# A change to a kernel

A Trainium2 kernel in raw Bass. Each change is traced through the code before it is run; then its result is given, and at the end why.

## The inputs

From the reference program:

~~~python
D_MODEL = 1024
BATCH = 1
SEQ = 256
DEPTH = 1
CHUNK = 64
N_META = 16
Q_BLOCK = 128
EPS = 1e-6
GLA_HEADS = 4
GLA_DK = 64
GLA_DV = 128
GLA_GATE_RANK = 16
GLA_TAU = 16.0
GLA_QK = GLA_HEADS * GLA_DK
GLA_VW = GLA_HEADS * GLA_DV
MLA_HEADS = 4
MLA_Q_RANK = 256
MLA_KV_RANK = 128
MLA_NOPE = 128
MLA_ROPE = 64
MLA_V = 128
MLA_OUT = MLA_HEADS * MLA_V
ROPE_BASE = 10000.0
D_MIX = GLA_VW + MLA_OUT
IN_WIDTHS = (GLA_QK, GLA_QK, GLA_VW, GLA_VW, GLA_GATE_RANK, MLA_Q_RANK, MLA_KV_RANK, MLA_ROPE)
D_IN = sum(IN_WIDTHS)
N_GROUPS = 8
EXPERTS_PER_GROUP = 8
N_EXPERTS = N_GROUPS * EXPERTS_PER_GROUP
TOP_K = 2
D_EXPERT = 512
MOE_BLOCK = 128
DEPTH_2 = 2
N_MEM = 256
N_MIXERS = 2
D_MIX_2 = D_MODEL
XA_HEADS = 4
XA_HEAD_DIM = D_MODEL // 16
D_XA = XA_HEADS * XA_HEAD_DIM
D_TOK = D_MIX_2 - D_XA
CONV_WIDTH = 3
ML_HEADS = 4
ML_HEAD_DIM = D_TOK // ML_HEADS
ML_CHUNK = 64
QK_CONV_WIDTH = 4
D_FF = 256 * int(math.ceil(8 * D_MODEL / 3 / 256))
LN_EPS = 1e-5
def setup_inputs(seed=0):
    out = dict(first_inputs(seed))
    for name, value in second_inputs(seed + 1).items():
        if name != "x":
            out[name + "_2"] = value
    return out
def setup_inputs(seed=0):
    import zlib
    import numpy as np
    out = dict(_drawn_inputs(seed))
    spreads = {}
    factors = {'gla_out_norm': 17.936,
     'mla_q_norm': 5.203,
     'mla_kv_norm': 6.314,
     'router_group_b': 33.719,
     'router_expert_b': 21.985,
     'head_norm_g_2': 29.938,
     'gla_b_a': 3.688,
     'ffn_norm': 7.242}
    for name, (base, spread) in spreads.items():
        noise = np.random.default_rng([zlib.crc32(name.encode()), seed]).standard_normal(out[name].shape)
        drawn = base * np.exp(spread * noise) if base else spread * noise
        out[name] = __import__('jax').numpy.asarray(drawn.astype(out[name].dtype))
    for name, factor in factors.items():
        out[name] = (out[name] * factor).astype(out[name].dtype)
    return out
~~~

## The kernel

This version passes the check below. Parts that the changes do not touch are left out, as marked.

~~~python
import numpy as np
from contextlib import ExitStack
import concourse.bass as bass
from concourse import mybir
F32 = mybir.dt.float32
I32 = mybir.dt.int32
ALU = mybir.AluOpType
ACT = mybir.ActivationFunctionType
AX = mybir.AxisListType
P = 128
D = 1024
KD = D // P
S = 256
TT = S // P
META = 16
L = S + META
CH = 64
# ... lines 18 to 20 left out
BIG = 1e30
GH, DK, DV = 4, 64, 128
RANK, TAU = 16, 16.0
MH, NOPE, ROPE, MV = 4, 128, 64, 128
# ... lines 25 to 28 left out
NG, EG, NE, DE = 8, 8, 64, 512
SLOT = 32
FAR = 65536.0
QUAD = P // SLOT
ASSIGN = S * 2
QUADS = NE // QUAD
RANKS = S // SLOT
OVER_BLOCKS = ASSIGN // (SLOT + 1)
OVER_QUADS = -(-OVER_BLOCKS // QUAD)
OVER_AT = QUADS // 2
SLOTS = 8
XCHUNKS = 3 * NE
XH, XD = 4, 64
NM = 256
TOK = 768
HH, HD = 4, 192
# ... lines 45 to 65 left out
def mid(ap, n):
    return ap.unsqueeze(2).broadcast_to([ap.shape[0], ap.shape[1], n])
def rep(ap, n):
    return ap.unsqueeze(1).broadcast_to([ap.shape[0], n, ap.shape[1]])
# ... lines 70 to 81 left out
MLA = counts("kn0", "kn1", "rope", "qn", "vv", "vvm", "s0", "s1", "s2", "s3", "pt0", "pt1", "o")
ROUTE = counts("h0", "h1", "t0", "t1", "logits", "rank", "be")
A_PROJ = counts("al", "kr", "sqkv", "sqql", "k0", "k1", "q", "v0", "v1", "vm")
# ... lines 85 to 90 left out
class Front:
    def __init__(self, K, M, E, Y):
        self.K, self.M, self.E, self.Y, self.nc, self.ps, self.dram = K, M, E, Y, K.nc, K.ps, K.dram
        sem = K.sem
        self.ld = {n: sem("f_ld_" + n) for n in ("x0", "x1", "meta", "small", "params", "a", "lat", "k", "q", "v", "r", "out", "mem", "kv")}
        self.made, self.shown, self.masked = sem("f_made"), sem("f_shown"), sem("f_masked")
        self.turned, self.proj, self.gla, self.mla, self.mem, self.route = (
            sem("f_" + n) for n in ("turned", "proj", "gla", "mla", "mem", "route"))
        self.a_norm, self.a_proj, self.a_gla, self.a_mla, self.a_mem, self.a_route = (
            sem("f_a_" + n) for n in ("norm", "proj", "gla", "mla", "mem", "route"))
        self.v_u, self.v_ut, self.v_gla, self.v_mla, self.v_route = (sem("f_v_" + n) for n in ("u", "ut", "gla", "mla", "route"))
    def sync(self, sp):
        K, M, Y, ld, dram = self.K, self.M, self.Y, self.ld, self.dram
# ... lines 104 to 109 left out
        sp.dma_start(M.Wa[:, :, 0:ROPE], w_in[:, :, C_KR:C_KR + ROPE]).then_inc(ld["a"], 16)
        sp.dma_start(M.Wa[:, :, ROPE:ROPE + RANK], w_in[:, :, C_A:C_A + RANK]).then_inc(ld["a"], 16)
        sp.dma_start(M.Wlat[:, :, :], w_in[:, :, C_QL:C_QL + QR + KVR]).then_inc(ld["lat"], 16)
        sp.dma_start(M.Wk[:, :, :], w_in[:, :, C_K:C_K + GH * DK]).then_inc(ld["k"], 16)
        sp.dma_start(M.Wq[:, :, :], w_in[:, :, C_Q:C_Q + GH * DK]).then_inc(ld["q"], 16)
        sp.dma_start(M.Wv[:, :, :], w_in[:, :, C_V:C_V + GH * DV]).then_inc(ld["v"], 16)
# ... lines 116 to 128 left out
        sp.dma_start(M.Wr[:, :, :], w_in[:, :, C_R:C_R + GH * DV]).then_inc(ld["r"], 16)
# ... lines 130 to 135 left out
        sp.dma_start(Y.mem[:, :, :], dram["mem_2"][0].rearrange("(t p) d -> p t d", p=P)).then_inc(ld["mem"], 16)
        sp.dma_start(K.wout[:, :, :], dram["w_out"][0].rearrange("(k p) n -> p k n", p=P)).then_inc(ld["out"], 16)
        sp.wait_ge(self.proj, PROJ["r"])
        sp.wait_ge(self.v_gla, V_GLA["ke"])
        sp.wait_ge(self.a_gla, A_GLA["dec"])
# ... lines 141 to 147 stand in the diff
                sp.wait_ge(self.route, ROUTE["h1"])
            if c == 6:
                sp.wait_ge(self.v_route, V_ROUTE["gexp"])
# ... lines 151 to 158 stand in the diff
        uS = M.uT
        us = M.uT[:, :, META:L]
        def group(o, lhs, rhs):
            for k in range(KD):
                i = pe.matmul(o, lhs(k), rhs(k), start=(k == 0), stop=(k == KD - 1))
            return i
        pe.wait_ge(self.made, 1)
# ... lines 166 to 181 left out
        group(ps[0:ROPE + RANK, 5, 0:L], lambda k: M.Wa[:, k, :], lambda k: uS[:, k, :]).then_inc(self.proj, 1)
        pe.wait_ge(ld["lat"], 16)
        group(ps[:, 6, 0:L], lambda k: M.Wlat[:, k, QR:QR + KVR], lambda k: uS[:, k, :]).then_inc(self.proj, 1)
        for m in range(2):
            i = group(ps[:, 7, m * S:(m + 1) * S], lambda k: M.Wlat[:, k, m * P:(m + 1) * P], lambda k: us[:, k, :])
        i.then_inc(self.proj, 1)
        pe.wait_ge(ld["small"], 80)
        pe.wait_ge(self.a_proj, A_PROJ["al"])
        for pair in range(2):
            i = pe.matmul(ps[:, pair, 0:L], M.wa2[:, pair * P:(pair + 1) * P], M.alT[:, :], start=True, stop=True)
        i.then_inc(self.proj, 1)
        pe.wait_ge(ld["k"], 16)
        group(ps[:, 2, 0:L], lambda k: M.Wk[:, k, 0:P], lambda k: uS[:, k, :]).then_inc(self.proj, 1)
        pe.wait_ge(self.made, 2)
        pe.wait_ge(self.a_proj, A_PROJ["sqkv"])
        pe.matmul(ps[:, 4, 0:L], M.inv128[:, :], M.sqkv[:, :], start=True, stop=True).then_inc(self.proj, 1)
        pe.wait_ge(self.a_proj, A_PROJ["sqql"])
        for m in range(2):
            i = pe.matmul(ps[:, 5, 0:S], M.inv256[:, :], M.sqql[:, m, :], start=(m == 0), stop=(m == 1))
        i.then_inc(self.proj, 1)
        group(ps[:, 3, 0:L], lambda k: M.Wk[:, k, P:2 * P], lambda k: uS[:, k, :]).then_inc(self.proj, 1)
        pe.wait_ge(ld["q"], 16)
        pe.wait_ge(self.v_gla, V_GLA["x"])
        for pair in range(2):
            i = group(ps[:, 0, pair * S:(pair + 1) * S], lambda k: M.Wq[:, k, pair * P:(pair + 1) * P], lambda k: us[:, k, :])
# ... lines 207 to 220 stand in the diff
                for k in range(2):
                    i = pe.matmul(ps[:, b, pair * S:(pair + 1) * S], w[:, k, 2 * pair:2 * pair + 2, :].rearrange("p h n -> p (h n)"),
                                  M.qlT[:, k, :], start=(k == 0), stop=(k == 1))
        i.then_inc(self.mla, 1)
        for k in range(KD):
            j = k % 4
            i = pe.matmul(ps[32 * j:32 * (j + 1), 3, :], uS[:, k, 0:32], M.Wv[:, k, :], start=(k < 4), stop=(k >= 4))
        i.then_inc(self.proj, 1)
        pe.wait_ge(self.a_mla, A_MLA["kn0"])
        for hh in range(MH):
# ... lines 231 to 233 left out
        i.then_inc(self.mla, 1)
# ... lines 235 to 238 left out
        i.then_inc(self.mla, 1)
        pe.wait_ge(self.a_proj, A_PROJ["v1"])
        pe.matmul(ps[0:META, 2, :], M.kvT[:, 0:META], wv, start=True, stop=True).then_inc(self.mla, 1)
        pe.wait_ge(self.v_gla, V_GLA["ke"])
        pe.wait_ge(self.a_proj, A_PROJ["vm"])
        pe.wait_ge(self.v_mla, V_MLA["qr"])
# ... lines 245 to 256 left out
        pe.wait_ge(ld["mem"], 16)
        for t in range(TT):
            pe.wait_ge(self.a_mla, A_MLA["qn"] if t == 0 else A_MLA["vv"])
            for k in range(KD):
                i = pe.transpose(ps[:, 4 + 2 * t + k // 4, (k % 4) * P:(k % 4 + 1) * P], Y.mem[:, t, k * P:(k + 1) * P], K.ident[:, :])
            i.then_inc(self.mem, 1)
        pe.wait_ge(ld["r"], 16)
        for n in range(2):
# ... lines 265 to 267 left out
            i.then_inc(self.proj, 1)
        pe.wait_ge(self.a_gla, A_GLA["kem"])
        for n, (b, lo) in enumerate(((3, 0), (3, S), (0, 0), (0, S))):
            for hh in range(GH):
                pair, par = divmod(hh, 2)
# ... lines 273 to 279 left out
            i.then_inc(self.gla, 1)
        def scores(qt, bank, n):
            for hh in range(MH):
                b, lo = bank(hh)
# ... lines 284 to 294 stand in the diff
        scores(1, lambda hh: ((1, 2, 4, 5)[hh], 0), L)
        def keys(x):
            if x == 0:
                pe.wait_ge(ld["kv"], 32)
            group(ps[:, 0, x * NM:(x + 1) * NM], lambda k: Y.wkv0[:, k, x * P:(x + 1) * P], lambda k: Y.memT[:, k, :]).then_inc(self.mem, 1)
        def values(x):
            group(ps[:, 1, x * 256:(x + 1) * 256], lambda k: Y.memT[:, k, x * P:(x + 1) * P], lambda k: Y.wkv0[:, k, 256:512])\
                .then_inc(self.mem, 1)
        pe.wait_ge(self.masked, 2)
        pe.wait_ge(self.v_gla, V_GLA["st3"])
        for t in range(TT):
            for hh in range(GH):
                pair, par = divmod(hh, 2)
# ... lines 308 to 313 left out
        for qt in range(TT):
            pe.wait_ge(self.v_mla, V_MLA["p0"] if qt == 0 else V_MLA["p1"])
# ... lines 316 to 320 left out
            i.then_inc(self.mla, 1)
        for n in range(2):
            pe.wait_ge(self.a_gla, A_GLA["sq"])
            pe.wait_ge(self.v_mla, V_MLA["p1"])
# ... lines 325 to 329 left out
        for hh in range(MH):
# ... lines 331 to 335 left out
        i.then_inc(self.mla, 1)
# ... lines 337 to 349 left out
            i.then_inc(self.route, 1)
        keys(0)
        for t in range(TT):
            pe.wait_ge(self.v_route, V_ROUTE["u0"] + t)
# ... lines 354 to 380 stand in the diff
                    i = pe.matmul(ps[:, 7, x * 256:(x + 1) * 256], Y.memT[:, k, x * P:(x + 1) * P], Y.wv1[:, k, :],
                                  start=(k == 0), stop=(k == KD - 1))
        i.then_inc(self.mem, 1)
    def blocks(self, pe):
        K, M, ps = self.K, self.M, self.ps
        pe.wait_ge(self.v_route, V_ROUTE["cmp"])
        pe.matmul(ps[0:1, 7, 0:OVER_QUADS * QUAD], K.ones[0:NE, 0:1], M.cmp[:, :], start=True, stop=True).then_inc(self.route, 1)
    def scalar(self, a):
        K, M, Y, ps, ld, dram = self.K, self.M, self.Y, self.ps, self.ld, self.dram
        def copy(dst, src, sem, **kw):
            a.activation(dst, src, ACT.Copy, **kw).then_inc(sem, 1)
# ... lines 392 to 404 left out
        root(M.rsM[:, :], M.ssM[:, :], META).then_inc(self.a_norm, 1)
# ... lines 406 to 411 left out
        a.wait_ge(self.proj, PROJ["a"])
        copy(M.alT[:, :], ps[ROPE:ROPE + RANK, 5, 0:L], self.a_proj)
        copy(M.krS[:, :], ps[0:ROPE, 5, 0:L], self.a_proj)
        a.wait_ge(self.proj, PROJ["kv"])
        a.activation(M.sqkv[:, :], ps[:, 6, 0:L], ACT.Square).then_inc(self.a_proj, 1)
        a.wait_ge(self.proj, PROJ["ql"])
        a.activation(M.sqql[:, :, :], ps[:, 7, :].rearrange("p (m t) -> p m t", m=2), ACT.Square).then_inc(self.a_proj, 1)
        a.wait_ge(self.proj, PROJ["okv"])
        root(M.rk[:, :], ps[:, 4, 0:L], P).then_inc(self.a_mla, 1)
        a.wait_ge(self.proj, PROJ["oql"])
        root(M.rq[:, :], ps[:, 5, 0:S], P).then_inc(self.a_mla, 1)
# ... lines 423 to 425 left out
        for pair in range(2):
            a.wait_ge(self.proj, PROJ["k0"] if pair == 0 else PROJ["k1"])
# ... lines 428 to 432 left out
        a.activation(M.dec[:, :, 1:NCH + 1], M.gb[:, :, META + CH - 1:L:CH], ACT.Exp, scale=1.0 / TAU).then_inc(self.a_gla, 1)
        a.wait_ge(self.proj, PROJ["q"])
# ... lines 435 to 451 left out
        a.wait_ge(self.made, 3)
# ... lines 453 to 459 left out
        for t in range(TT):
            a.wait_ge(self.mem, t + 1)
            for b in range(2):
                copy(Y.memT[:, 4 * b:4 * b + 4, t * P:(t + 1) * P], ps[:, 4 + 2 * t + b, :].rearrange("p (k n) -> p k n", k=4), self.a_mem)
        for n in range(2):
            a.wait_ge(self.proj, PROJ["r0"] + n)
            a.activation(M.rg[:, 2 * n:2 * n + 2, :], ps[:, 4 + n, :].rearrange("p (h t) -> p h t", h=2), ACT.Silu).then_inc(self.a_gla, 1)
        a.activation(M.warm[:, :], K.eps[:, 0:1], ACT.Exp)
        for qt in range(TT):
            for hh in range(MH):
                n = qt * MH + hh
                if hh % 2 == 0:
                    a.wait_ge(self.v_mla, V_MLA["m0"] + n // 2)
# ... lines 473 to 478 left out
        a.wait_ge(self.mla, MLA["pt0"])
        copy(M.pTa[:, :, 0:P], ps[:, 6, :].rearrange("p (h t) -> p h t", h=MH), self.a_mla)
        copy(M.pTm[:, :, 0:P], ps[0:META, 7, :].rearrange("p (h t) -> p h t", h=MH), self.a_mla)
        a.wait_ge(self.mla, MLA["pt1"])
# ... lines 483 to 491 left out
        a.wait_ge(self.mla, MLA["o"])
# ... lines 493 to 497 left out
        a.wait_ge(self.mem, 4)
        for par in range(2):
            a.activation(K.memk[:, 0, par::2, :], ps[64 * par:64 * (par + 1), 0, :].rearrange("p (m t) -> p m t", m=2), ACT.Copy)
        a.wait_ge(self.v_route, V_ROUTE["gexp"])
        a.activation(M.ge8[:, :, :], M.ge8[:, :, :], ACT.Exp).then_inc(self.a_route, 1)
        a.wait_ge(self.v_route, V_ROUTE["dexp"])
# ... lines 504 to 518 stand in the diff
    def vector(self, v):
        K, M, ps, ld = self.K, self.M, self.ps, self.ld
        c = lambda i: K.vc(v, i)
        G8 = lambda ap, n: ap.unsqueeze(2).broadcast_to([P, TT, n])
        natural = lambda t, b: ps[:, 2 * t + b, :].rearrange("p (k n) -> p k n", k=4)
# ... lines 524 to 535 left out
        for t in range(TT):
            for b in range(2):
                v.wait_ge(self.turned, 2 * t + b + 1)
                v.tensor_tensor(M.uT[:, 4 * b:4 * b + 4, META + t * P:META + (t + 1) * P], natural(t, b),
                                mid(M.mixg[:, 4 * b:4 * b + 4], P), ALU.mult).then_inc(self.v_ut, 1)
        v.wait_ge(self.turned, 5)
        v.tensor_tensor(M.uT[:, :, 0:META], ps[:, 4, 0:KD * META].rearrange("p (k n) -> p k n", k=KD),
                        mid(M.mixg[:, :], META), ALU.mult).then_inc(self.v_ut, 1)
        x, e, l, b = M.gx, M.ge, M.gl, M.gb
        v.wait_ge(self.proj, PROJ["gate"])
        v.wait_ge(self.made, 2)
# ... lines 547 to 549 left out
        v.wait_ge(self.v_gla, V_GLA["x"])
        v.scalar_tensor_tensor(out=e[:, :, :], in0=x[:, :, :], scalar=-1.0, in1=x[:, :, :], op0=ALU.mult, op1=ALU.min).then_inc(self.v_gla, 1)
        v.wait_ge(ld["params"], 16 * N_PARAMS)
        v.wait_ge(self.a_proj, A_PROJ["kr"])
        HR = ROPE // 2
# ... lines 555 to 562 stand in the diff
        v.wait_ge(self.a_mla, A_MLA["rq"])
        c(v.reciprocal(M.rq[:, :], M.rq[:, :]))
        for m in range(2):
            i = v.scalar_tensor_tensor(out=M.qlT[:, m, :], in0=ps[:, 7, m * S:(m + 1) * S], scalar=M.qg[:, m:m + 1], in1=M.rq[:, :],
                                       op0=ALU.mult, op1=ALU.mult)
        i.then_inc(self.v_mla, 1)
# ... lines 569 to 573 left out
        v.wait_ge(self.a_proj, A_PROJ["k1"])
        v.wait_ge(self.v_mla, V_MLA["ql"])
        c(v.tensor_tensor(M.ke[:, :, :], M.kT[:, :, :], l[:, :, :], ALU.mult))
        v.tensor_copy(M.kem[:, :, :, 0:META], M.ke[:, :, 0:META].unsqueeze(2).broadcast_to([P, 2, 4, META]))
        v.wait_ge(self.a_proj, A_PROJ["q"])
        for par in range(2):
            r = slice(64 * par, 64 * (par + 1))
            i = v.tensor_tensor(M.qz[r, :, par, :], M.qT[r, :, :], e[r, :, META:L], ALU.mult)
# ... lines 582 to 590 stand in the diff
            v.wait_ge(self.gla, GLA["u1"] if n < 2 else GLA["u3"])
            if n:
                c(v.tensor_tensor(M.st[:, n, :, :], M.st[:, n - 1, :, :], u(n), ALU.add))
                i = v.tensor_tensor(M.st[:, n, :, :], M.st[:, n, :, :], mid(M.dec[:, :, n], DV), ALU.mult)
            else:
                i = v.tensor_tensor(M.st[:, n, :, :], u(n), mid(M.dec[:, :, n], DV), ALU.mult)
            i.then_inc(self.v_gla, 1)
            v.wait_ge(self.v_gla, V_GLA["st0"] + n)
        def highest(n, src):
            v.wait_ge(self.mla, MLA["s0"] + n)
            c(v.tensor_reduce(M.mx[:, 2 * n:2 * n + 2], src, AX.X, ALU.max))
            v.tensor_scalar(M.mx[:, 2 * n:2 * n + 2], M.mx[:, 2 * n:2 * n + 2], -SCALE, None, ALU.mult).then_inc(self.v_mla, 1)
        def normal(qt):
            n = MH * qt
            w = META + P if qt == 0 else L
            v.wait_ge(self.a_mla, A_MLA["p0"] + n + MH - 1)
# ... lines 607 to 609 left out
            i.then_inc(self.v_mla, 1)
# ... lines 611 to 635 left out
        for t in range(TT):
            v.wait_ge(self.route, ROUTE["t0"] + t)
# ... lines 638 to 647 left out
        v.tensor_tensor(M.ge8[:, :, :], gl, G8(M.t0[:, :], NG), ALU.subtract).then_inc(self.v_route, 1)
# ... lines 649 to 662 left out
        v.tensor_tensor(M.ee[:, :], M.m2[:, :], M.m1[:, :], ALU.subtract).then_inc(self.v_route, 1)
# ... lines 664 to 668 left out
        v.tensor_tensor(M.hot[:, :, :], M.x1[:, :, :], M.x2[:, :, :], ALU.add).then_inc(self.v_route, 1)
# ... lines 670 to 684 left out
    def marked(self, v, pos, slot):
        K, M = self.K, self.M
        at = [M.gtm[:, 0:2 * TT * NE // (RANKS - 1) + 1, :].rearrange("p e r -> p (e r)")[:, n * TT * NE:(n + 1) * TT * NE]
              .rearrange("p (t e) -> p t e", t=TT) for n in range(2)]
        for n, mark in enumerate((M.x1, M.x2)):
            i = v.tensor_tensor(at[n], mark[:, :, :], pos[:, :, :], ALU.mult)
        K.vc(v, i)
        for n in range(2):
            i = v.tensor_reduce(slot[:, n, :], at[n], AX.X, ALU.add)
        K.vc(v, i)
# ... lines 695 to 701 stand in the diff
        v.tensor_copy(K.table[:, OVER_QUADS * QUAD:OVER_QUADS * QUAD + 1], M.ends[0:1, NE - 1:NE])
        c(v.scalar_tensor_tensor(out=M.nb[:, :], in0=M.nb[:, :], scalar=float(SLOT), in1=M.off[:, :], op0=ALU.mult, op1=ALU.add))
        c(v.scalar_tensor_tensor(out=M.e64[:, :, :], in0=M.hot[:, :, :], scalar=1.0 / FAR, in1=rep(M.nb[:, :], TT), op0=ALU.mult, op1=ALU.mult))
        c(v.tensor_tensor(M.pos[:, :, :], M.pos[:, :, :], M.e64[:, :, :], ALU.add))
        self.marked(v, M.pos, K.slot)
        c(v.tensor_scalar(K.slot[:, :, :], K.slot[:, :, :], float(-NE * SLOT), None, ALU.add))
        c(v.tensor_tensor(M.e64[0:NE, 0, :], M.ends[0:NE, :], K.ident[0:NE, 0:NE], ALU.mult))
        c(v.tensor_reduce(M.ecol[:, :], M.e64[0:NE, 0, :], AX.X, ALU.add))
        v.tensor_scalar(M.cmp[:, :], K.iota[0:NE, 0:OVER_QUADS * QUAD], M.ecol[:, 0:1], None, ALU.is_ge).then_inc(self.v_route, 1)
    def table(self, v):
        K, M, ps = self.K, self.M, self.ps
        v.wait_ge(self.route, ROUTE["be"])
        v.tensor_scalar(K.table[:, 0:OVER_QUADS * QUAD], ps[0:1, 7, 0:OVER_QUADS * QUAD], float(NE - 1), None, ALU.min).then_inc(self.v_route, 1)
    def gpsimd(self, g):
        K, M = self.K, self.M
        K.pc(g, g.memset(K.ident[:, :], 0.0))
        g.affine_select(out=K.ident[:, :], in_=K.ident[:, :], compare_op=ALU.not_equal, fill=1.0, base=0, pattern=[[-1, P]],
                        channel_multiplier=1).then_inc(self.made, 1)
# ... lines 720 to 732 stand in the diff
        K.pc(g, g.memset(K.ones[:, :], 1.0))
        K.pc(g, g.affine_select(out=K.earlier[:, :], in_=K.ones[:, :], compare_op=ALU.is_gt, fill=0.0, base=0, pattern=[[1, P]],
                                channel_multiplier=-1))
        K.pc(g, g.iota(K.iota_i[:, :], [[1, P]], base=0, channel_multiplier=0))
        K.pc(g, g.tensor_copy(K.iota[:, :], K.iota_i[:, :]))
        g.tensor_scalar(K.iotaq[:, :], K.iota[:, 0:QUADS], float(P), None, ALU.mult).then_inc(self.made, 1)
        g.wait_ge(self.made, 2)
# ... lines 740 to 746 stand in the diff
                                    pattern=[[0, GH], [1, P]], channel_multiplier=-1))
            g.memset(M.att[0:CH, t, :, CH:P], 0.0).then_inc(self.masked, 1)
            g.wait_ge(self.masked, t + 1)
        g.wait_ge(self.a_gla, A_GLA["r"])
        g.tensor_tensor(M.rg[:, :, :], M.rg[:, :, :], mid(M.gg[:, :], S), ALU.mult).then_inc(self.masked, 1)
        g.wait_ge(self.masked, 3)
# ... lines 753 to 760 stand in the diff
class Experts:
    def __init__(self, K, E, N, X, front):
        sem = K.sem
        self.front = front
        self.K, self.E, self.N, self.X, self.nc, self.ps = K, E, N, X, K.nc, K.ps
        self.spent = sem("e_spent")
        (self.select, self.x_mm, self.x_out, self.mix_mm, self.mix_out, self.gate_out, self.hid, self.h_mm, self.h_out, self.y_out,
         self.c_mm, self.summed) = (sem("e_" + n) for n in ("select", "x_mm", "x_out", "mix_mm", "mix_out", "gate_out", "hid", "h_mm",
# ... lines 769 to 773 left out
        (self.o_gate_mm, self.o_up_mm, self.o_done, self.o_select, self.o_x_mm, self.o_x_out, self.o_mix_out, self.o_gate, self.o_hid,
         self.o_h_mm, self.o_h_out, self.o_y, self.o_c_mm, self.o_chain, self.o_reuse, self.o_summed) = (
            sem("o_" + n) for n in ("gate_mm", "up_mm", "done", "select", "x_mm", "x_out", "mix_out", "gate", "hid", "h_mm", "h_out",
# ... lines 777 to 781 left out
    def sync(self, sp):
        K, E = self.K, self.E
        src = [K.dram["expert_w_" + kind][0].rearrange("e (p k) n -> e p (k n)", p=P) for kind in ("gate", "up", "down")]
        for c in range(SLOTS, XCHUNKS):
            if c == 3 * QUAD * OVER_AT:
                used = self.over(sp)
                with sp.Fori(0, OVER_QUADS) as q:
                    with sp.If(used > q * QUAD):
# ... lines 790 to 798 left out
                        sp.sem_inc(self.o_reuse, 1)
            sp.wait_ge(self.spent, c - SLOTS + 1)
            dst = E.W[:, c % SLOTS, :]
            if c >= XCHUNKS - QUAD:
                dst = dst.rearrange("p (e k n) -> p e k n", e=QUAD, k=2)
                for k in range(2):
                    sp.dma_start(dst[:, :, k, :], expert_chunk(K, c)[:, :, k, :]).then_inc(E.arrived[c % SLOTS], 16)
                continue
            sp.dma_start(dst, expert_chunk(K, c)).then_inc(E.arrived[c % SLOTS], 16)
    def tensor(self, pe):
        K, E, N, ps = self.K, self.E, self.N, self.ps
# ... lines 810 to 854 left out
        def pick(q):
# ... lines 856 to 934 left out
        K, E, N, ps, dram = self.K, self.E, self.N, self.ps, self.K.dram
# ... lines 936 to 982 left out
        K, E, N, ps = self.K, self.E, self.N, self.ps
# ... lines 984 to 996 left out
        K, E, N, ps = self.K, self.E, self.N, self.ps
# ... lines 998 to 1080 left out
RING = 8
FPOS = 3 * NFC
AT_CONV = FPOS
AT_FFN = [0, FPOS + 14, 2 * FPOS + 14, 3 * FPOS + 31]
# ... lines 1085 to 1099 left out
def whole(K, M, E, N, X, Y, out):
    nc, ps, sem, dram, h = K.nc, K.ps, K.sem, K.dram, K.h
# ... lines 1102 to 1111 left out
    W = X.ring
# ... lines 1113 to 1121 left out
    E, QE = CW - 1, QW - 1
    SC = XD ** -0.5
    w8 = lambda i: W[:, i % RING, :].rearrange("p (k c) -> p k c", k=KD)
    w2 = lambda i: W[:, i % RING, :].rearrange("p (f c) -> p f c", f=2)
# ... lines 1126 to 1134 left out
    with nc.Block() as block:
# ... lines 1136 to 1173 left out
        def _(pe):
# ... lines 1175 to 1187 left out
            def ffn(n, j):
                at, t0, t1 = AT_FFN[n], slice(0, P), slice(P, S)
# ... lines 1190 to 1267 left out
            def group(i, bank):
                wait_chunk(pe, i)
                for f2 in range(2):
                    for k in range(KD):
                        mm = pe.matmul(ps[:, bank, f2 * S:(f2 + 1) * S], w8(i)[:, k, f2 * P:(f2 + 1) * P], N.xT[:, k, :],
                                       start=(k == 0), stop=(k == KD - 1))
                mm.then_inc(s["spent"], 1)
# ... lines 1275 to 1363 left out
            def lstm():
# ... lines 1365 to 1415 left out
                PART = [(0, 1, 0), (2, 1, 64), (3, 4, 0), (5, 4, 64)]
# ... lines 1417 to 1419 left out
                for st in range(TT):
                    for hh in range(HH):
                        o = ps[:, 4 + hh // 2, (hh % 2) * S:(hh % 2 + 1) * S] if st == 0 else ps[:, 6, hh * P:(hh + 1) * P]
                        A, B, lo = PART[hh]
# ... lines 1424 to 1464 left out
        def _(a):
# ... lines 1466 to 1489 left out
            def ffn(n, j, first=False):
# ... lines 1491 to 1496 left out
                def keep(c):
                    base = 4 if c % 2 == 0 else 0
# ... lines 1499 to 1576 left out
        def _(v):
# ... lines 1578 to 1622 left out
            def merged(n, j, scale, last):
                add = lambda t, m, x: K.vc.mark(v.scalar_tensor_tensor(out=h[:, t, m * 512:(m + 1) * 512], in0=x, scalar=scale,
# ... lines 1625 to 1686 left out
            def weight_sums(n, x):
# ... lines 1688 to 1696 left out
                if x < 2 * NFC:
                    o, w = o.rearrange("p j (k f) -> p j k f", k=4), w8(i)
                    a11, a12, a21, a22 = w[:, 0:4, 0:P], w[:, 4:8, 0:P], w[:, 0:4, P:FC], w[:, 4:8, P:FC]
                    first = K.vc.mark(v.tensor_tensor(o[:, 0], a21, a22, ALU.add))
# ... lines 1701 to 1704 left out
                else:
                    w = w2(i)
                    b11, b12, b21, b22 = w[:, 0, 0:512], w[:, 0, 512:D], w[:, 1, 0:512], w[:, 1, 512:D]
                    first = K.vc.mark(v.tensor_tensor(o[:, 0], b12, b11, ALU.subtract))
# ... lines 1709 to 1712 left out
            def token_sums(n, j):
# ... lines 1714 to 1716 left out
                first = K.vc.mark(v.tensor_tensor(N.xs[:, 0], b12, b11, ALU.subtract))
# ... lines 1718 to 1721 left out
            def ffn(n, j):
                at = AT_FFN[n]
                def post(cc):
# ... lines 1725 to 1730 left out
                    base = 4 if cc % 2 == 0 else 0
# ... lines 1732 to 1735 left out
                    one = N.p1[:, cc % 2, :, :]
# ... lines 1737 to 1748 left out
                    v.tensor_tensor(N.hT[:, cc, :, :], N.act[:, cc % 2, :, :], N.cb[:, cc % 2, :, 1, :], ALU.mult).then_inc(s["hid"], 1)
                def hidden_sums(cc):
# ... lines 1751 to 1754 left out
                    first = K.vc.mark(v.tensor_tensor(o[:, 0], x[:, 1], x[:, 3], ALU.add))
# ... lines 1756 to 1829 left out
            def lstm():
# ... lines 1831 to 1855 left out
                def values(n):
                    v.wait_ge(s["spent"], at + 8 + n)
                    for t in range(TT):
                        lo = n * FC
                        while lo < (n + 1) * FC:
                            hh, off = divmod(lo, HD)
                            m = min(HD - off, (n + 1) * FC - lo)
                            i = v.tensor_copy(X.va[:, t, hh, off:off + m], ps[:, n, t * FC + lo - n * FC:t * FC + lo - n * FC + m])
                            lo += m
                    i.then_inc(ls["va"], 1)
# ... lines 1866 to 1946 left out
        def _(g):
            front.gpsimd(g)
            g.wait_ge(ls["wt"], TT * HH)
            g.affine_select(out=X.wt[:, 0, :, 0:P], in_=X.wt[:, 0, :, 0:P], compare_op=ALU.is_ge, fill=0.0, base=0,
                            pattern=[[0, HH], [1, P]], channel_multiplier=-1).then_inc(ls["masked"], 1)
            g.affine_select(out=X.wt[:, 1, :, P:S], in_=X.wt[:, 1, :, P:S], compare_op=ALU.is_ge, fill=0.0, base=0,
                            pattern=[[0, HH], [1, P]], channel_multiplier=-1).then_inc(ls["masked"], 1)
# ... lines 1954 to 1957 left out
def place(nc, into, prefix, at, end, **shapes):
    for name, (shape, dt) in shapes.items():
        into.tiles[name] = nc.alloc_sbuf_tensor_at(prefix + name, list(shape), dt, offset=at)
        at += -(-int(np.prod(shape[1:])) * 4 // 32) * 32
        assert at <= end, (name, at - end)
    return at
def f(*shape):
    return (shape, F32)
def network(nc, dram, out):
    K = Kit()
    K.nc, K.dram = nc, dram
    with ExitStack() as ctx:
        K.sem = lambda name: ctx.enter_context(nc.semaphore(name))
        K.vc, K.ac, K.pc = Chain(K.sem("v_chain")), Chain(K.sem("a_chain")), Chain(K.sem("p_chain"))
        K.ps = ctx.enter_context(nc.psum_tensor("banks", [P, 8, 512], F32))
        base = -(-nc.sbuf_base // 32) * 32
        size = (nc.sbuf_usable_end - base) // 128 * 128
        ctx.enter_context(nc.sbuf_tensor("arena", [P, size // 4], F32))
        end = base + size
# ... lines 1977 to 1980 left out
        N, E, M, X, Y = Kit(), Kit(), Kit(), Kit(), Kit()
# ... lines 1982 to 1985 left out
        A = end - SLOTS * 16384
        T = [A + n * 16384 for n in range(SLOTS)]
        place(nc, E, "e_", A, end, W=f(P, SLOTS, 4 * D))
        place(nc, X, "x_", A, T[4], ring=f(P, RING, KD * FC))
        low = place(nc, K, "k_", work, A, u=f(P, TT, D))
        E.arrived = [K.sem(f"e_arrived{n}") for n in range(SLOTS)]
        M.fng = E.fng
        place(nc, M, "p_", T[0], T[1], Wk=f(P, KD, GH * DK), Wq=f(P, KD, GH * DK))
        place(nc, M, "p_", T[1], T[2], Wa=f(P, KD, ROPE + RANK), Wlat=f(P, KD, QR + KVR))
        place(nc, M, "p_", T[2], T[3], Wv=f(P, KD, GH * DV))
        place(nc, M, "p_", T[3], T[4], Wr=f(P, KD, GH * DV))
# ... lines 1997 to 2008 stand in the diff
        place(nc, M, "p_", c1, c1 + 4096, sqkv=f(P, L), krS=f(ROPE, L), rt=f(ROPE, L))
        w0 = place(nc, M, "w_", low, A, v=f(P, TT, GH * DV), qz=f(P, 2, 2, S))
        w1 = place(nc, M, "w_", w0, A, wqn=f(P, 2, MH, NOPE))
        w2 = place(nc, M, "w_", w1, A, vM=f(P, GH * DV), kem=f(P, 2, 4, 2 * META))
        w3 = place(nc, M, "w_", w2, A, wqr=f(P, 2, MH, ROPE), wqs=f(P, 2, MH, ROPE), wkvb=f(P, 1024), cos=f(P, L), sin=f(P, L), qlT=f(P, 2, S),
# ... lines 2014 to 2040 stand in the diff
        xe = place(nc, X, "x_", n1, A - 4096, mixT=f(P, KD, S), qx=f(XD, XH, S), xo=f(P, TT, XH * XD),
              og=f(P, TT, TOK), room=f(P, 10, P), xmx=f(P, TT * XH), xsum=f(P, TT * XH), wgate=f(P, KD, 2 * HH), bg=f(32 + HH, 1), hg=f(P, TOK))
        place(nc, X, "x_", xe, A - 4096, fx=f(HH, S), fe=f(HH, S),
              ar=f(HH, S), Mr=f(HH, S), em=f(HH, S), col=f(P, 16), den=f(P, TT * HH, 1), hst=f(P, 8, 6), hmv=f(P, 8, 2), hrs=f(P, 8))
        place(nc, X, "x_", n1, A - 4096, act=f(P, 2, 4, P), cb=f(P, 2, 4, 2, P), us=f(P, 3, 2, P), xs=f(P, 4, 4, P), p1=f(P, 2, 2, P))
        place(nc, X, "x_", xe, A - 4096, hs=f(P, 4, 4, P))
# ... lines 2047 to 2050 left out
        N.xT, N.b, N.act, N.hT, N.cb, N.us, N.xs, N.ud, N.sums, N.hs, N.p1, N.pd = X.xT, X.b, X.act, X.hT, X.cb, X.us, X.xs, X.ud, X.sums, X.hs, X.p1, X.pd
        X.hh = X.pad[:, :, :].rearrange("p i t -> p (i t)")[:, 0:TT * TOK].rearrange("p (t n) -> p t n", t=TT)
# ... lines 2053 to 2060 left out
def rotary_tables():
    pos = np.concatenate([META + np.arange(S), np.arange(META)]).astype(np.float32)
# ... lines 2063 to 2066 left out
def kernel(**inputs):
# ... lines 2068 to 2072 left out
    dram = {name: nc.dram_tensor("in_" + name, a.shape, mybir.dt.from_np(a.dtype), kind="ExternalInput").ap()
# ... lines 2074 to 2078 left out
~~~

## The check

Each version is built for the chip and then run in the instruction-level simulator with its race detector on. The run must end, and the outputs must be finite and agree with the reference within bounds. A version can fail by a data race, a semaphore race, a deadlock, NaN or inf, wrong values, a read of memory that it has not written, or a refusal by the build. The simulator fills memory that was never written with NaN and refuses most reads of bytes that still belong to an earlier tile.

## Change 1, to the kernel above

~~~diff
--- before.py
+++ after.py
@@ -141,7 +141,7 @@
         wkv = [dram["w_kv_mem_2"][l].rearrange("(k p) n -> p k n", p=P) for l in range(2)]
         sp.dma_start(Y.wkv0[:, :, :], wkv[0]).then_inc(ld["kv"], 16)
         sp.dma_start(Y.wk10[:, :, :], wkv[1][:, :, 0:P]).then_inc(ld["kv"], 16)
-        for c in range(SLOTS):
+        for c in (0, 1, 2, 3, 4, 5, 7, 6):
             if c == 0:
                 sp.wait_ge(self.mla, MLA["o"])
             if c == 3:
@@ -151,8 +151,6 @@
                 sp.dma_start(Y.wk11[:, :, :], wkv[1][:, :, P:256]).then_inc(ld["kv"], 16)
                 sp.dma_start(Y.wv1[:, :, :], wkv[1][:, :, 256:512]).then_inc(ld["kv"], 16)
                 sp.wait_ge(self.mem, 6)
-            if c == 7:
-                sp.wait_ge(self.mem, 7)
             sp.dma_start(self.E.W[:, c, :], expert_chunk(K, c)).then_inc(self.E.arrived[c], 16)
     def tensor(self, pe):
         K, M, Y, ps, ld = self.K, self.M, self.Y, self.ps, self.ld
@@ -207,14 +205,14 @@
         i.then_inc(self.proj, 1)
         pe.wait_ge(ld["v"], 16)
         group(ps[:, 1, :], lambda k: us[:, k, 0:P], lambda k: M.Wv[:, k, :]).then_inc(self.proj, 1)
+        pe.wait_ge(self.a_proj, A_PROJ["k1"])
+        group(ps[:, 2, :], lambda k: us[:, k, P:S], lambda k: M.Wv[:, k, :]).then_inc(self.proj, 1)
         pe.wait_ge(ld["params"], 16 * N_PARAMS)
         pe.wait_ge(self.v_mla, V_MLA["ql"])
         for hh in range(MH):
             i = pe.matmul(ps[:, 4 + hh, 0:L], M.wkvb[:, hh * 256:hh * 256 + NOPE], M.kvT[:, :], start=True, stop=True)
             if hh % 2:
                 i.then_inc(self.mla, 1)
-        pe.wait_ge(self.a_proj, A_PROJ["k1"])
-        group(ps[:, 2, :], lambda k: us[:, k, P:S], lambda k: M.Wv[:, k, :]).then_inc(self.proj, 1)
         pe.wait_ge(self.a_proj, A_PROJ["v0"])
         for w, b in ((M.wqr, 0), (M.wqs, 1)):
             for pair in range(2):
@@ -284,11 +282,11 @@
                 o = lambda a, z: ps[:, b, lo + a:lo + z]
                 q = slice(qt * P, (qt + 1) * P)
                 pe.matmul(o(0, n), M.qn[:, hh, q], M.kn[:, hh, 0:n], start=True, stop=False)
-                pe.matmul(o(0, n), M.qr[:, hh // 2, q], M.krz[:, hh % 2, 0:n], start=False, stop=False)
-                i = pe.matmul(o(n - CH, n), M.late[:, :], K.ones[0:1, 0:CH], start=False, stop=True)
+                i = pe.matmul(o(0, n), M.qr[:, hh, q], M.krz[:, qt, 0:n], start=False, stop=True)
                 if hh % 2:
                     i.then_inc(self.mla, 1)
         pe.wait_ge(self.a_mem, 4)
+        pe.wait_ge(self.made, 4)
         scores(0, lambda hh: (6 + hh // 2, (hh % 2) * S), META + P)
         pe.wait_ge(self.a_gla, A_GLA["att"])
         pe.wait_ge(self.a_gla, A_GLA["r"])
@@ -354,27 +352,27 @@
             for k in range(KD):
                 i = pe.transpose(ps[:, 4 + 2 * t + k // 4, (k % 4) * P:(k % 4 + 1) * P], K.u[:, t, k * P:(k + 1) * P], K.ident[:, :])
             i.then_inc(self.route, 1)
-        keys(1)
         for t in range(TT):
             pe.wait_ge(self.v_route, V_ROUTE["ut0"] + t)
             for k in range(KD):
                 i = pe.matmul(ps[:, 4 + 2 * t, 0:NG + NE], M.rT[:, k, t * P:(t + 1) * P], M.wr[:, k, :], start=(k == 0), stop=(k == KD - 1))
         i.then_inc(self.route, 1)
+        keys(1)
         values(0)
-        values(1)
         pe.wait_ge(self.v_route, V_ROUTE["hot"])
         pe.matmul(ps[:, 5, 0:NE], K.earlier[:, :], M.hot[:, 0, :], start=True, stop=True)
         pe.matmul(ps[:, 5, NE:2 * NE], K.earlier[:, :], M.hot[:, 1, :], start=True, stop=False)
         pe.matmul(ps[:, 5, NE:2 * NE], K.ones[:, :], M.hot[:, 0, :], start=False, stop=True)
         pe.matmul(ps[:, 5, 2 * NE:3 * NE], K.ones[:, :], M.hot[:, 0, :], start=True, stop=False)
         pe.matmul(ps[:, 5, 2 * NE:3 * NE], K.ones[:, :], M.hot[:, 1, :], start=False, stop=True).then_inc(self.route, 1)
-        group(ps[:, 2, 0:NM], lambda k: Y.wk10[:, k, :], lambda k: Y.memT[:, k, :]).then_inc(self.mem, 1)
+        values(1)
     def late_memory(self, pe, q):
         Y, ps = self.Y, self.ps
         if q == 1:
             pe.wait_ge(self.ld["kv"], 64)
-            for k in range(KD):
-                i = pe.matmul(ps[:, 7, 0:NM], Y.wk11[:, k, :], Y.memT[:, k, :], start=(k == 0), stop=(k == KD - 1))
+            for x, w in enumerate((Y.wk10, Y.wk11)):
+                for k in range(KD):
+                    i = pe.matmul(ps[:, 7, x * NM:(x + 1) * NM], w[:, k, :], Y.memT[:, k, :], start=(k == 0), stop=(k == KD - 1))
         else:
             for x in range(2):
                 for k in range(KD):
@@ -504,15 +502,12 @@
         a.activation(M.ee[:, :], M.ee[:, :], ACT.Exp).then_inc(self.a_route, 1)
         a.wait_ge(self.mem, 6)
         a.activation(K.memv[:, 0, :, :], ps[:, 1, :].rearrange("p (t n) -> p t n", t=TT), ACT.Copy)
-        a.wait_ge(self.mem, 7)
-        for par in range(2):
-            a.activation(K.memk[:, 1, par, :], ps[64 * par:64 * (par + 1), 2, 0:NM], ACT.Copy)
     def late_memory_out(self, a, q):
         K, ps = self.K, self.ps
-        a.wait_ge(self.mem, 7 + q)
+        a.wait_ge(self.mem, 6 + q)
         if q == 1:
-            a.activation(K.memk[:, 1, 2, :], ps[0:64, 7, 0:NM], ACT.Copy)
-            i = a.activation(K.memk[:, 1, 3, :], ps[64:128, 7, 0:NM], ACT.Copy)
+            for par in range(2):
+                i = a.activation(K.memk[:, 1, par::2, :], ps[64 * par:64 * (par + 1), 7, :].rearrange("p (m t) -> p m t", m=2), ACT.Copy)
         else:
             i = a.activation(K.memv[:, 1, :, :], ps[:, 7, :].rearrange("p (t n) -> p t n", t=TT), ACT.Copy)
         i.then_inc(self.a_mem, 1)
@@ -555,8 +550,8 @@
         c(v.tensor_tensor(M.rt[0:HR, :], M.krS[HR:ROPE, :], M.sin[HR:ROPE, :], ALU.mult))
         c(v.tensor_tensor(M.rt[HR:ROPE, :], M.krS[0:HR, :], M.sin[0:HR, :], ALU.mult))
         c(v.tensor_tensor(M.krS[:, :], M.krS[:, :], M.cos[0:ROPE, :], ALU.mult))
-        v.tensor_tensor(M.krz[0:ROPE, 0, :], M.krS[:, :], M.rt[:, :], ALU.subtract)
-        v.tensor_tensor(M.krz[ROPE:P, 1, :], M.krS[:, :], M.rt[:, :], ALU.subtract)
+        for qt in range(TT):
+            v.tensor_tensor(M.krz[0:ROPE, qt, :], M.krS[:, :], M.rt[:, :], ALU.subtract)
         v.wait_ge(self.a_mla, A_MLA["rk"])
         c(v.reciprocal(M.rk[:, :], M.rk[:, :]))
         v.scalar_tensor_tensor(out=M.kvT[:, :], in0=ps[:, 6, 0:L], scalar=M.kvg[:, 0:1], in1=M.rk[:, :], op0=ALU.mult, op1=ALU.mult)
@@ -582,9 +577,12 @@
         i.then_inc(self.v_gla, 1)
         v.wait_ge(self.mla, MLA["rope"])
         rq = lambda bank: ps[:, bank, :].rearrange("p (n t) -> p n t", n=2)
-        c(v.tensor_tensor(M.qr[:, :, :], rq(0), rep(M.cos[:, META:L], 2), ALU.mult))
+        v.tensor_tensor(M.rtc[:, :, :], rq(0), rep(M.cos[:, META:L], 2), ALU.mult)
         c(v.tensor_tensor(M.rtq[:, :, :], rq(1), rep(M.sin[:, META:L], 2), ALU.mult))
-        v.tensor_tensor(M.qr[:, :, :], M.qr[:, :, :], M.rtq[:, :, :], ALU.add).then_inc(self.v_mla, 1)
+        for par in range(2):
+            r = slice(ROPE * par, ROPE * (par + 1))
+            i = v.tensor_tensor(M.qr[0:ROPE, par::2, :], M.rtc[r, :, :], M.rtq[r, :, :], ALU.add)
+        i.then_inc(self.v_mla, 1)
         v.wait_ge(self.a_gla, A_GLA["dec"])
         u = lambda n: ps[:, 3 - 3 * (n // 2), (n % 2) * S:(n % 2 + 1) * S].rearrange("p (n e) -> p n e", n=2)
         for n in range(NCH):
@@ -695,7 +693,7 @@
     def bounds(self, v):
         K, M, ps = self.K, self.M, self.ps
         c = lambda i: K.vc(v, i)
-        c(v.tensor_tensor(M.gtm[:, :, :], mid(M.cnt[:, :], RANKS - 1), M.i32[:, :, 1:RANKS], ALU.is_gt))
+        c(v.tensor_tensor(M.gtm[:, :, :], mid(M.cnt[:, :], RANKS - 1), rep(M.i32[:, 1:RANKS], NE), ALU.is_gt))
         c(v.tensor_reduce(M.nb[:, :], M.gtm[:, :, :], AX.X, ALU.add))
         c(v.tensor_tensor_scan(M.ends[:, :], K.ones[:, 0:NE], M.nb[:, :], 0.0, ALU.mult, ALU.add))
         c(v.tensor_tensor(M.nb[:, :], M.ends[:, :], M.nb[:, :], ALU.subtract))
@@ -720,13 +718,13 @@
         g.wait_ge(self.made, 1)
         K.pc(g, g.memset(M.inv128[:, :], 1.0 / 128))
         K.pc(g, g.memset(M.inv256[:, :], 1.0 / 256))
-        K.pc(g, g.memset(M.krz[ROPE:P, 0, :], 0.0))
-        K.pc(g, g.memset(M.krz[0:ROPE, 1, :], 0.0))
+        K.pc(g, g.memset(M.krz[ROPE:ROPE + 1, :, :], 0.0))
+        for qt in range(TT):
+            seen = META + (qt + 1) * P
+            K.pc(g, g.memset(M.krz[ROPE:ROPE + 1, qt, seen - CH:seen], 1.0))
         K.pc(g, g.memset(M.qz[64:P, :, 0, :], 0.0))
         K.pc(g, g.memset(M.qz[0:64, :, 1, :], 0.0))
         K.pc(g, g.memset(M.kem[:, :, :, META:2 * META], 0.0))
-        K.pc(g, g.memset(M.late[:, CH:P], 0.0))
-        K.pc(g, g.memset(M.late[:, 0:CH], -BIG))
         K.pc(g, g.memset(M.keep[:, :, :], 1.0))
         K.pc(g, g.memset(M.keep[:, :, 0:1], 0.0))
         K.pc(g, g.memset(M.keep[:, :, META:L:CH], 0.0))
@@ -740,7 +738,12 @@
         g.wait_ge(self.proj, PROJ["ql"])
         K.pc(g, g.memset(M.ke_t[64:P, :, 0, :], 0.0))
         g.memset(M.ke_t[0:64, :, 1, :], 0.0).then_inc(self.made, 1)
-        g.wait_ge(self.made, 3)
+        g.wait_ge(self.mla, MLA["rope"])
+        halves = M.qr[ROPE:ROPE + 1, :, :].rearrange("p h (t c) -> p (h t) c", t=TT)
+        g.memset(halves[:, :, 0:CH], -BIG)
+        K.pc(g, g.memset(halves[:, :, CH:P], 0.0))
+        g.sem_inc(self.made, 1)
+        g.wait_ge(self.made, 4)
         for t in range(TT):
             g.wait_ge(self.a_gla, A_GLA["att0"] + t)
             K.pc(g, g.affine_select(out=M.att[:, t, :, :], in_=M.att[:, t, :, :], compare_op=ALU.is_ge, fill=0.0, base=0,
@@ -753,8 +756,8 @@
         g.wait_ge(self.mla, MLA["s0"])
         K.pc(g, g.iota(M.i8i[:, :, :], [[0, TT], [1, EG]], base=-EG, channel_multiplier=0))
         K.pc(g, g.tensor_copy(M.i8[:, :, :], M.i8i[:, :, :]))
-        K.pc(g, g.iota(M.i32i[:, :, :], [[0, NE], [SLOT, RANKS]], base=0, channel_multiplier=0))
-        K.pc(g, g.tensor_copy(M.i32[:, :, :], M.i32i[:, :, :]))
+        K.pc(g, g.iota(M.i32i[:, :], [[SLOT, RANKS]], base=0, channel_multiplier=0))
+        K.pc(g, g.tensor_copy(M.i32[:, :], M.i32i[:, :]))
         K.pc(g, g.iota(M.e32i[:, :], [[SLOT, NE]], base=0, channel_multiplier=0))
         K.pc(g, g.tensor_copy(M.e32[:, :], M.e32i[:, :]))
         g.tensor_scalar(M.off[:, :], M.e32[:, :], -1.0, float((NE - 1) * SLOT), ALU.mult, ALU.add).then_inc(self.masked, 1)
@@ -1997,12 +2000,11 @@
         place(nc, K, "k_", T[4], T[6], wout=f(P, KD, D))
         place(nc, M, "p_", T[6], end, hM=f(META, D), uM=f(META, D), uT=f(P, KD, L), qT=f(P, 2, S), kT=f(P, 2, L), gx=f(P, 2, L), ge=f(P, 2, L),
               gl=f(P, 2, L), gb=f(P, 2, L), keep=f(P, 2, L))
-        place(nc, M, "q_", T[0], T[1], kn=f(P, MH, L), qn=f(P, MH, S), qr=f(P, 2, S), vv=f(P, TT, MH * MV))
+        place(nc, M, "q_", T[0], T[1], kn=f(P, MH, L), qn=f(P, MH, S), vv=f(P, TT, MH * MV))
         place(nc, M, "q_", T[1], T[2], sc=f(P, TT * MH, L), ke_t=f(P, TT, 2, S), kem_t=f(P, S), vvM=f(META, MH * MV))
         place(nc, M, "q_", T[2], T[3], pTa=f(P, MH, S), pTb=f(P, MH, P), pTm=f(META, MH, S), att=f(P, TT, GH, P))
         place(nc, M, "q_", T[3], T[4], sq=f(P, GH, S), rinv=f(P, GH, S), yT=f(P, KD, S))
         place(nc, Y, "y_", T[6], T[7], wkv0=f(P, KD, 512))
-        place(nc, Y, "y_", T[7], end, wk10=f(P, KD, P))
         place(nc, Y, "y_", work, low, mem=f(P, TT, D))
         place(nc, M, "q_", work, low, st=f(P, NCH, 2, DV))
         place(nc, M, "p_", c0, c1, junk=f(P, D), sqql=f(P, 2, S), alT=f(RANK, L))
@@ -2014,27 +2016,29 @@
                    kvT=f(P, L))
         w4 = place(nc, M, "w_", w3, A, wr=f(P, KD, NG + NE), br=f(P, NG + NE))
         k0 = max(w4, low + 31 * 1024)
-        w4 = place(nc, M, "w_", k0, A, ke=f(P, 2, L), krz=f(P, 2, L))
-        w5 = place(nc, M, "w_", w4, A, wa2=f(RANK, GH * DK), late=f(1, P), inv128=f(P, P), inv256=f(P, P),
+        w4 = place(nc, M, "w_", k0, A, ke=f(P, 2, L), krz=f(ROPE + 1, 2, L))
+        w5 = place(nc, M, "w_", w4, A, wa2=f(RANK, GH * DK), inv128=f(P, P), inv256=f(P, P),
                    mixg=f(P, KD), ba=f(P, 2), gg=f(P, GH), qg=f(P, 2), kvg=f(P, 1), ss=f(P, TT), rs=f(P, TT), ssM=f(META, 1), rsM=f(META, 1),
                    dec=f(P, 2, NCH + 1), mx=f(P, TT * MH), rsum=f(P, TT * MH), warm=f(P, 1))
         place(nc, Y, "y_", w5, A, memT=f(P, KD, NM))
-        place(nc, Y, "y_", w5 - 12288, w5, wk11=f(P, KD, P), wv1=f(P, KD, 256))
+        place(nc, Y, "y_", w5 - 16384, w5, wk10=f(P, KD, P), wk11=f(P, KD, P), wv1=f(P, KD, 256))
         place(nc, M, "q_", low, w0, rT=f(P, KD, S))
         place(nc, M, "q_", w0, w1, rg=f(P, GH, S))
         place(nc, M, "p_", k0, w4, rk=f(P, L), rq=f(P, S))
         place(nc, M, "q_", k0, w4, junk2=f(P, D))
-        place(nc, M, "p_", w5, A, rtq=f(P, 2, S))
-        place(nc, M, "r_", w2, w3, lg=f(P, TT, NG + NE), t0=f(P, TT), t1=f(P, TT), ge8=f(P, TT, NG), tmp8=f(P, TT, EG),
-              gh=f(P, TT, NG), gp=f(P, TT), e64=f(P, TT, NE), sel=f(P, TT, EG), m1=f(P, TT), m2=f(P, TT), h1=f(P, TT, EG),
-              h2=f(P, TT, EG), ee=f(P, TT), x1=f(P, TT, NE), x2=f(P, TT, NE), hot=f(P, TT, NE), cnt=f(P, NE),
-              gtm=f(P, NE, RANKS - 1), nb=f(P, NE), ends=f(P, NE), ecol=f(NE, 1), cmp=f(NE, OVER_QUADS * QUAD), pos=f(P, TT, NE),
-              i8=f(P, TT, EG), i8i=((P, TT, EG), I32), i32=f(P, NE, RANKS), i32i=((P, NE, RANKS), I32), e32i=((P, NE), I32),
-              e32=f(P, NE), off=f(P, NE), first=f(P, 2, TT))
-        n1 = place(nc, E, "e_", low, A, one=f(P, 4, TT, P), pick=f(P, TT, P), mix=f(P, TT, P), mixT=f(P, 2, TT, P), act=f(P, DE),
-                   xT=f(P, 2, KD, P), hid=f(P, DE), hT=f(P, 4, P))
+        place(nc, M, "p_", w5, A, rtq=f(P, 2, S), rtc=f(P, 2, S))
+        place(nc, M, "q_", w2, w3, qr=f(ROPE + 1, MH, S))
+        n0 = place(nc, E, "e_", low, A, one=f(P, 4, TT, P), pick=f(P, TT, P), mix=f(P, TT, P), mixT=f(P, 2, TT, P))
+        n1 = place(nc, E, "e_", n0, A, act=f(P, DE), hid=f(P, DE), xT=f(P, 2, KD, P), hT=f(P, 4, P))
+        place(nc, E, "e_", n0, n1, y=f(P, D))
+        late = w5 - 12288
+        place(nc, M, "r_", n0, n0 + 2048, lg=f(P, TT, NG + NE), t0=f(P, TT), t1=f(P, TT), ge8=f(P, TT, NG), tmp8=f(P, TT, EG), gh=f(P, TT, NG),
+              gp=f(P, TT), sel=f(P, TT, EG), m1=f(P, TT), m2=f(P, TT), h1=f(P, TT, EG), h2=f(P, TT, EG), ee=f(P, TT))
+        place(nc, M, "r_", n0 + 2048, n0 + 4096, cnt=f(P, NE), nb=f(P, NE), ends=f(P, NE), first=f(P, 2, TT))
+        place(nc, M, "r_", n0 + 8192, late - 4096, e64=f(P, TT, NE), x1=f(P, TT, NE), x2=f(P, TT, NE), hot=f(P, TT, NE),
+              gtm=f(P, NE, RANKS - 1), i8=f(P, TT, EG), i8i=((P, TT, EG), I32), i32=f(P, RANKS), i32i=((P, RANKS), I32), e32i=((P, NE), I32),
+              ecol=f(NE, 1), cmp=f(NE, OVER_QUADS * QUAD), pos=f(P, TT, NE), e32=f(P, NE), off=f(P, NE))
         place(nc, N, "n_", w5 - 12288, w5, lnr=f(104, P), cqr=f(66, P))
-        n1 = place(nc, E, "e_", n1, w5 - 12288, y=f(P, D))
         place(nc, N, "n_", A - 4096, A, g=f(P, D))
         n1 = place(nc, X, "x_", low, A, b=f(P, D))
         place(nc, X, "x_", work, low, xT=f(P, KD, S))
~~~

### Trace

1. Hunks in order.
- Sync queue: slot order becomes 0..5, 7, 6, and the `mem` 7 wait goes.
- PE: the `v1` projection (bank 2) moves ahead of the `kn` products.
- Scores: `late` goes. Its mask becomes contraction row 64 of `qr` and `krz`, with a new wait `made` 4.
- PE: `keys(1)` and `values(1)` move. The `wk10` product moves from bank 2 to bank 7 in `late_memory`.
- ScalarE: the `mem` 7 copy goes, and `late_memory_out` waits for `6 + q`.
- VectorE: `krz`, `rtc` and `qr` change form. `bounds` broadcasts a small `i32`.
- GpSimd: memsets of row 64, and a fourth `made`.
- Layout: `qr` goes to `w2`, `wk10` to `w5 - 16384`, `y` over `act` and `hid`, and the `r_` tensors into three pieces.

2. Mask arithmetic. For qt=0, n = 144 and `seen` = 16+128 = 144, so ones lie in columns 80:144. For qt=1, `seen` = 272 = L, giving 208:272. `halves` has 4*2 blocks of 128, with -BIG in 0:64 of each. The product puts -BIG exactly where `o(n - CH, n)` had it, and zero elsewhere. K = 65 is within 128 rows, and both operands start at partition 0. The values match.

3. Does `qr` keep its head order? Old pair index `hh // 2` and parity `hh % 2`; `M.qr[0:ROPE, par::2, :]` takes `rtc[r, pair]` for head 2*pair+par. It does. The two inputs start in the same quadrant (0 or 64), so the VectorE quadrant hazard is absent.

4. Who orders row 64? GpSimd waits for `MLA["rope"]`, writes two memsets, passes the chain, then increments `made` to 4. Both memsets sit on partition 64, hence on one Q7 core in queue order. The Trainium skill, GPSIMD Engine Reference, only warns about consecutive Pool instructions touching another core's partitions. PE waits `made` 4 before `scores(0)`. Rope products need nothing from this Pool wait, and ScalarE's `made` 3 comes earlier, so no cycle shows here.

5. `v1` move. The new place waits `A_PROJ["k1"]`. VectorE reaches `ql` through `rk` and `rq`, both fed by PE groups already issued. `proj` still counts v0 then v1. The ScalarE lines around the k copies are left out; the printed lines show no cycle.

6. Memory counts. Transposes give 2, keys 3 and 4, values 5 and 6, late 7 and 8. ScalarE waits 4, 6, then 7 and 8. Keys 1 now follows the logits, while ScalarE's wait for 4 does not feed them. In bank 7, x=0 and x=1 go to 0:256 and 256:512, each a finished group, and `par::2` matches the layer 0 copy. Consistent.

7. Slot 7 without `mem` 7: `wk10` no longer lives in T[7], and the waits of slots 0 and 3 precede it. Slot 6 still waits `mem` 6 for `wkv0`. Closed.

8. Layout in bytes from `low`.
- `v`+`qz`: w0 = 8192. `wqn`: w1 = 12288. `vM`+`kem`: w2 = 15360.
- `wqr` to 17408, `wqs` to 19456, `wkvb` to 23552, `cos` to 24640, `sin` to 25728, `qlT` to 27776, `kvT` to w3 = 28864.
- `wr` 2304 and `br` 288 give 31456, so k0 = 31744.
- `ke` and `krz` are 2176 each: w4 = 36096.
- `wa2` 1024, `inv128` and `inv256` 1024, nine small ones 288, `dec` (2x5 floats) 64, `mx`, `rsum`, `warm` 96: 2496. So w5 = 38592.
- `wk10` starts at 38592-16384 = 22208 and ends at 26304; `wk11` ends at 30400, `wv1` at 38592.

9. `qr` is 4*256*4 = 4096, 15360..19456, exactly over `wqr` and `wqs`, whose last reads end with `rope`. Both writers wait for it. Safe.

10. Is `wk10`'s early DMA safe against `wkvb`, `cos`, `sin` and `qlT`? It is still issued right after `wkv0`, behind `PROJ["r"]`. PE passes `V_MLA["qr"]`, and issues its `wkvb` products, before that projection. The cos and sin reads precede `qr`. Safe at issue.

11. `r_` pieces. The third starts at 16384: e64, x1, x2, hot 2048; gtm 1792; i8 and i8i 128; i32 and i32i 64; e32i 256; ecol 32; cmp 64; pos 512; e32 and off 512. That is 5408, ending at 21792, below 22208. GpSimd's iotas begin at 20224, past `qr`. This piece clears `wk10`.

12. Expert tensors. `one` 4096, `pick` 1024, `mix` 1024, `mixT` 2048: n0 = 8192. `act` 10240, `hid` 12288, `xT` 20480, `hT` 22528. Does `hT` clear `wk10` at 22208? It does not: 22208..22528 belongs to both, 320 bytes per partition. The place call limits this group by `A`, so no assertion sees it. Before the change `wk10` was in T[7], and `wk11` began at 26816, above `y`'s end at 26624. The 512 bytes of `late` that went account for the gap: with them the start would be 22720.

13. Are both live together? `wk10` is filled early, since `keys(0)` waits kv 32, which covers `wkv0` and `wk10`. It is now read only in `late_memory` at q == 1, under kv 64. Nothing reloads it. `hT` is the transposed hidden state of every quad, so quad 0 writes all of it. The shared bytes are `wk10[:, 0, 0:80]` and `hT[:, 3, 48:128]`. The call site of `late_memory` is left out, but its argument 1 and its place in the expert phase put it after quad 0's work began. Reading after `hT`'s write gives activations instead of weights for one of eight contraction blocks and 80 of 128 outputs.

14. Would that be a race instead? PE must wait for quad 0's `hT` before its down product, so if the late products follow, write and read are ordered and the contents are simply wrong. If they precede it, an unordered write is possible. The first is likelier.

15. `y` over `act` and `hid`: whether the next quad's `act` waits for the combine's read of `y` lies in omitted lines. It is a second possible fault, a race, undecided here.

16. Weighing. The mask, `qr` and counter changes hold. The overlap of `hT` with `wk10` is fixed by arithmetic and spoils layer 1 memory keys with finite values. The forecast is a mismatch with the reference; a reported race on `wk10` or `y` is the alternative.

Verdict before the run: it gives wrong values (chance of passing: 17 in 100).

### Result

The version read memory that it had not written, or went out of bounds.

~~~text
RuntimeError: Attempt to read data for sbuf tensor y_wk10_147 (id: 105) accessed memory that's potentially conflicting with
  - e_hT_165 (line 1963, 
~~~

## Trying a fix

Step 12 found it: `y_wk10_147` is `wk10` at 22208, and `e_hT_165` is `hT` ending at 22528. The cut `(line 1963,` belongs to `e_hT_165`. Raising `k0` by 512 puts `wk10` at 22720; limiting the expert group to `w5 - 16384` makes `place` check it.

~~~diff
--- before.py
+++ after.py
@@ -2016,5 +2016,5 @@
                    kvT=f(P, L))
         w4 = place(nc, M, "w_", w3, A, wr=f(P, KD, NG + NE), br=f(P, NG + NE))
-        k0 = max(w4, low + 31 * 1024)
+        k0 = max(w4, low + 31 * 1024 + 512)
         w4 = place(nc, M, "w_", k0, A, ke=f(P, 2, L), krz=f(ROPE + 1, 2, L))
         w5 = place(nc, M, "w_", w4, A, wa2=f(RANK, GH * DK), inv128=f(P, P), inv256=f(P, P),
@@ -2030,5 +2030,5 @@
         place(nc, M, "q_", w2, w3, qr=f(ROPE + 1, MH, S))
         n0 = place(nc, E, "e_", low, A, one=f(P, 4, TT, P), pick=f(P, TT, P), mix=f(P, TT, P), mixT=f(P, 2, TT, P))
-        n1 = place(nc, E, "e_", n0, A, act=f(P, DE), hid=f(P, DE), xT=f(P, 2, KD, P), hT=f(P, 4, P))
+        n1 = place(nc, E, "e_", n0, w5 - 16384, act=f(P, DE), hid=f(P, DE), xT=f(P, 2, KD, P), hT=f(P, 4, P))
         place(nc, E, "e_", n0, n1, y=f(P, D))
         late = w5 - 12288
~~~

`w5` returns to 39104, its value before `late` went, so `memT` fits below `A` as it did. `wk10` spans 22720 to 26816, past `hT`. It now covers more of `qlT`, whose products precede `PROJ["r"]` in the PE queue. The main risk is a second fault hidden so far: `y` over `act` and `hid` rests on omitted waits. A pass is more likely than not. Chance of passing: 77 in 100.

The patched version passed the check.

The run confirms that the patched layout builds and passes; the patched version was not run on a chip. It cures the overlap and keeps the change, giving back only the 512 bytes that dropping `late` had freed. The tighter limit holds, since 22528 is below 22720, but no run tested it alone. That all `qlT` products precede `PROJ["r"]` rests partly on left-out lines. No other printed place needs the same mend.

## Why change 1 failed

The stated check decides the case: it refuses most reads of bytes now held by another tensor, this one among them. That `hT` had been written by then is inferred; the call site is not printed. Before the change `wk10` lay in T[7] and was read before the late products, with slot 7 waiting for `mem` 7. On a chip, where no printed line reloads `wk10`, activations would serve as key weights (not run).

The trace in hindsight. Steps 12 and 13 found the cause, and their sums recount exactly. Step 14 went wrong in what it made of them: "write and read are ordered and the contents are simply wrong". It weighed only a race against wrong values. It passed over the printed statement that the simulator "refuses most reads of bytes that still belong to an earlier tile". `wk10` and `hT` are separately placed tensors, so reading one after the other was written over it meets a refusal before any output is compared. Step 16 repeated the error in its forecast.

Step 15 named a second possible fault, `y` over `act` and `hid`. The patched version keeps that placement and its check reported nothing; whether the chip is safe there is not settled by that.

To carry over. When a tensor with a late read is moved into a region sized from another boundary, add up both ends in bytes against every group that may reach it, whatever its limit. Shared bytes alone are no fault. If another tensor is written over them between the fill and the late read, in an order that waits fix, and the simulator tracks ownership by tensor and refuses most such reads, forecast the refused read unless this read is one that it lets pass, not the wrong result a chip would give.
